# A change to a kernel

A Trainium2 kernel in raw Bass. Each change is traced through the code before it is run; then its result is given, and at the end why.

## The inputs

From the reference program:

~~~python
D_MODEL = 1024
BATCH = 1
SEQ = 1024
DEPTH = 1
DEC_BATCH = 8
DEC_SEQ = 1
PAST_LEN = 512
PAGE_SIZE = 128
R_HEADS = 4
R_DK = 128
R_DV = 256
R_CHUNK = 128
R_ROT_BASE = 10000.0
A_HEADS = 4
A_DQ = 64
A_DV = 2 * A_DQ
A_QBLOCK = 128
ROPE_THETA = 500000.0
ROT_DIM = A_DQ // 4
R_QK_W = R_HEADS * R_DK
R_V_W = R_HEADS * R_DV
A_QK_W = A_HEADS * 2 * A_DQ
A_V_W = A_HEADS * A_DV
_IN_SIZES = (R_QK_W, R_QK_W, R_V_W, A_QK_W, A_QK_W, A_V_W, D_MODEL, D_MODEL)
IN_COLS = sum(_IN_SIZES)
IN_SPLITS = tuple(int(s) for s in np.cumsum(_IN_SIZES)[:-1])
P_HEADS = 8
P_NKEYS = 128
P_NEXPERTS = P_NKEYS * P_NKEYS
P_DKEY = 256
P_TOPK = 16
P_TOKBLOCK = 128
NORM_EPS = 1e-6
SUBLN_EPS = 1e-5
kernel_name = 'retention_diffattn_peer_hybrid_step'
_drawn_inputs = setup_inputs
def setup_inputs(seed: int = 0) -> dict:
    key = jax.random.key(seed)
    ks = jax.random.split(key, 24)
    f32 = jnp.float32
    n_pages = PAST_LEN // PAGE_SIZE
    n_pool = (DEC_BATCH * n_pages * 5) // 4
    def nrm(k, shape, scale):
        return jax.random.normal(k, shape, f32) * scale
    def gain(k, shape):
        return 1.0 + 0.01 * jax.random.normal(k, shape, f32)
    page_table = jax.random.permutation(ks[5], n_pool)[:DEC_BATCH * n_pages].reshape(DEC_BATCH, n_pages).astype(jnp.int32)
    return {
        'x_prompt': nrm(ks[0], (BATCH, SEQ, D_MODEL), 1.0),
        'x_sample': nrm(ks[1], (DEC_BATCH, DEC_SEQ, D_MODEL), 1.0),
        'state_ret': nrm(ks[2], (DEPTH, DEC_BATCH, R_HEADS, R_DK, R_DV), 0.5),
        'cache_k': nrm(ks[3], (DEPTH, n_pool, PAGE_SIZE, A_HEADS, 2 * A_DQ), 1.0),
        'cache_v': nrm(ks[4], (DEPTH, n_pool, PAGE_SIZE, A_HEADS, A_DV), 1.0),
        'page_table': page_table,
        'g_mix': gain(ks[6], (DEPTH, D_MODEL)),
        'w_in': nrm(ks[7], (DEPTH, D_MODEL, IN_COLS), D_MODEL ** -0.5),
        'lam_q1': nrm(ks[8], (DEPTH, A_DQ), 0.1),
        'lam_k1': nrm(ks[9], (DEPTH, A_DQ), 0.1),
        'lam_q2': nrm(ks[10], (DEPTH, A_DQ), 0.1),
        'lam_k2': nrm(ks[11], (DEPTH, A_DQ), 0.1),
        'g_subln': gain(ks[12], (DEPTH, A_DV)),
        'w_br_ret': nrm(ks[13], (DEPTH, R_V_W, D_MODEL), R_V_W ** -0.5),
        'w_br_att': nrm(ks[14], (DEPTH, A_V_W, D_MODEL), A_V_W ** -0.5),
        'w_out': nrm(ks[15], (DEPTH, D_MODEL, D_MODEL), D_MODEL ** -0.5),
        'g_ffn': gain(ks[16], (DEPTH, D_MODEL)),
        'w_query': nrm(ks[17], (DEPTH, D_MODEL, P_HEADS * P_DKEY), D_MODEL ** -0.5),
        'sub_keys': nrm(ks[18], (DEPTH, P_HEADS, 2, P_NKEYS, P_DKEY // 2), (P_DKEY // 2) ** -0.5),
        'expert_u': nrm(ks[19], (DEPTH, P_NEXPERTS, D_MODEL), D_MODEL ** -0.5),
        'expert_v': nrm(ks[20], (DEPTH, P_NEXPERTS, D_MODEL), 0.5),
        'g_final': gain(ks[21], (D_MODEL,)),
    }
def setup_inputs(seed=0):
    import zlib
    import numpy as np
    out = dict(_drawn_inputs(seed))
    spreads = {}
    factors = {'lam_k1': 3.374, 'lam_q2': 3.456, 'g_subln': 65.031, 'g_final': 161.74, 'g_ffn': 18.113}
    for name, (base, spread) in spreads.items():
        noise = np.random.default_rng([zlib.crc32(name.encode()), seed]).standard_normal(out[name].shape)
        drawn = base * np.exp(spread * noise) if base else spread * noise
        out[name] = __import__('jax').numpy.asarray(drawn.astype(out[name].dtype))
    for name, factor in factors.items():
        out[name] = (out[name] * factor).astype(out[name].dtype)
    return out
~~~

## The kernel

This version passes the check below. Parts that the changes do not touch are left out, as marked.

~~~python
from contextlib import ExitStack
import numpy as np
import concourse.bass as bass
from concourse import mybir
from concourse.alu_op_type import AluOpType as ALU
F32 = mybir.dt.float32
F32R = mybir.dt.float32r
U32 = mybir.dt.uint32
I32 = mybir.dt.int32
ACT = mybir.ActivationFunctionType
AX_X = mybir.AxisListType.X
ds = bass.ds
P = 128
# ... lines 14 to 26 left out
PH, NK, TOPK = 8, 128, 16
# ... lines 28 to 34 left out
PICKS = PH * TOPK
# ... lines 36 to 50 left out
class Numbers:
    KEPT, STAGES = 52, (48, 48)
    def __init__(self, nc):
        self.nc, first = nc, min(nc.free_semaphores)
        self.all = range(first, first + self.KEPT + sum(self.STAGES))
# ... lines 56 to 77 left out
    def block(self, last=False):
        return self.enter_context(self.nc.Block(no_gpsimd_drain=not last))
class Memory:
# ... lines 81 to 83 left out
    def place(self, name, shape, first, last=None, dt=F32, top=False):
        last = first if last is None else last
        size = -(-int(np.prod(shape[1:])) * 4 // 32) * 32
        taken = sorted((lo, hi) for lo, hi, f, l in self.placed if f <= last and first <= l)
# ... lines 88 to 96 left out
        self.placed.append((lo, lo + size, first, last))
        self.last = lo
# ... lines 99 to 145 left out
class Lookup:
    BATCH = 2
    SLOTS = 7
    def __init__(self, nc, a, mem, numbers, h_dram, z_dram, sum_dram, first):
        self.nc, self.a, self.h_dram, self.z_dram, self.sum_dram = nc, a, h_dram, z_dram, sum_dram
        def keep(name, shape, first, dt=F32):
            return mem.place("lk_" + name, shape, first, FINAL, dt, top=True)
        self.ids, self.ids_s = keep("ids", [P, LT, PICKS], first - 1, U32), keep("ids_s", [P, PH], first, U32)
        self.gates, self.gates_s = keep("gates", [P, LT, PH, TOPK], first - 1), keep("gates_s", [P, PH], first)
        self.w = keep("weights", [P, 2, PICKS], first)
        self.z, self.sums = keep("z2_rows", [P, 2, D], first), keep("sums", [P, 2, D], first)
        self.slot = keep("rows", [P, self.SLOTS, 2 * D], first)
# ... lines 158 to 318 left out
def norm_phase(nc, a, ps, ident, mem, half, lam, ahead):
    with Scope(nc) as ctx:
# ... lines 321 to 358 left out
        def _(dve):
            link = Chain(dve, s_step)
            for i, u, it, t, lo, rows in tiles:
# ... lines 362 to 374 left out
                nc.vector.tensor_tensor(
                    half.columns(half.z, t, rows),
                    ps[:, 2 * u:2 * u + 2, :].rearrange("p b (c r) -> p (b c) r", r=P)[:, :, 0:rows],
                    gain[:, :].unsqueeze(2).to_broadcast([P, KD, rows]), ALU.mult).then_inc(kept[u], 1)
# ... lines 379 to 397 left out
def retention_phase(nc, a, ps, ident, mem, half, state, rows_s, ahead, look):
    M, T0, PROJ, W = len(half.whole), half.t0, WR // BANK, half.w_ret
    HAS_ROWS = M < len(half.tiles)
    HEAD, TAIL = 4, 1
    with Scope(nc) as ctx:
# ... lines 403 to 428 left out
        SCALE = float(RDK) ** -0.5
        log_decay = np.log(1.0 - 2.0 ** (-5.0 - np.arange(RH)))
        g_chunk = [float(np.exp(x * P)) for x in log_decay]
        NLINK = 5
# ... lines 433 to 531 left out
        def _(dve):
            def rotate(t, rows, out, base):
# ... lines 534 to 537 left out
                cb = cosr[0:rows, t:t + 1, :].to_broadcast([rows, 2 * RH, 64])
                sb_ = sinr[0:rows, t:t + 1, :].to_broadcast([rows, 2 * RH, 64])
# ... lines 540 to 547 left out
            def tile_rotate(t):
                rotate(t, P, rot[:, :, :, :], t * NLINK)
                dve.wait_ge(rotated, t + 1)
                nc.vector.tensor_tensor(kd[:, :, :], rot[:, RH:, :, :].rearrange("p h f two -> p h (f two)"),
                                        kdec[:, :].unsqueeze(2).to_broadcast([P, RH, P]),
                                        ALU.mult).then_inc(k_dec_ready, 1)
            def chunk(t):
# ... lines 555 to 581 left out
                nc.vector.tensor_tensor(rn[:, :, :], ps[:, 4:6, :].rearrange("p b (h e) -> p (b h) e", h=2),
                                        st[:, 3, :].unsqueeze(2).to_broadcast([P, RH, RDV]),
# ... lines 584 to 638 left out
def attention_projection(nc, a, ps, ident, mem, half, kT_dram, rows_s, ahead, look):
    M, T0, LO, HI = len(half.whole), half.t0, half.t0 * P, half.end * P
    HAS_ROWS = M < len(half.tiles)
# ... lines 642 to 644 left out
    with Scope(nc) as ctx:
# ... lines 646 to 725 left out
        def _(dve):
            def rotate(t, rows, out, x):
                dve.wait_ge(projected, t + 1)
                dve.wait_ge(copied, t + 1)
                cb = cosa[0:rows, t:t + 1, :].to_broadcast([rows, NG, 8])
                sb_ = sina[0:rows, t:t + 1, :].to_broadcast([rows, NG, 8])
# ... lines 732 to 774 left out
def attention_phase(nc, a, ps, ident, mem, half, lam, ahead, look):
    KT, VA = half.KT, half.VA
    with Scope(nc) as ctx:
# ... lines 778 to 786 left out
        first, M = half.whole[0][0], len(half.whole)
# ... lines 788 to 797 left out
        SC = float(ADQ) ** -0.5
        steps = [(first + m, h) for m in range(M) for h in range(AH)]
# ... lines 800 to 815 left out
        def _(pe):
            def scores(s, c):
# ... lines 818 to 821 left out
                for b in range(0, nk, BANK):
                    w = min(BANK, nk - b)
                    last = nc.tensor.matmul(ps[:, 2 * c + b // BANK, 0:w],
                                            half.q[c * ADQ:(c + 1) * ADQ, h, (t - first) * P:(t - first + 1) * P],
# ... lines 826 to 836 left out
            def values(s):
                t, h = steps[s]
                pe.wait_ge(kept, s + 1)
                m = t - first
# ... lines 841 to 863 left out
        def _(dve):
# ... lines 865 to 895 left out
            for s, (t, h) in enumerate(steps):
# ... lines 897 to 901 left out
                if t > first and h == 2:
                    square_tile(t - first - 1)
# ... lines 904 to 912 left out
            inv = st[:, 3, :, :].rearrange("p t h -> p (t h)").unsqueeze(2)
            for t in range(M):
                q = slice(t * AH, (t + 1) * AH)
                nc.vector.tensor_tensor(flat[:, q, :], flat[:, q, :], inv[:, q, :].to_broadcast([P, AH, ADV]),
                                        ALU.mult).then_inc(normed, 1)
            for m in range(M):
                dve.wait_ge(out_turned, m + 1)
                nc.vector.tensor_scalar(half.columns(half.a, first + m), ps[:, m, :].rearrange("p (h l) -> p h l", h=AH),
                                        gain[:, 0:1], 1.0 - LAM_INIT, ALU.mult, ALU.mult).then_inc(out_stored, 1)
        @block.scalar
        def _(act):
# ... lines 924 to 947 left out
            for s, (t, h) in enumerate(steps):
# ... lines 949 to 953 left out
                if t > first and h == 1:
                    keep_out(t - first - 1)
# ... lines 956 to 960 left out
def sample_phase(nc, a, ps, ident, mem, half, rows_s, lam):
    J = NS * RH
    R = 2 * J
    with Scope(nc) as ctx:
# ... lines 965 to 1008 left out
        SCALE, SC = float(RDK) ** -0.5, float(ADQ) ** -0.5
        gamma = [float(np.exp(np.log(1.0 - 2.0 ** (-5.0 - h)))) for h in range(RH)]
# ... lines 1011 to 1138 left out
        def _(dve):
# ... lines 1140 to 1200 left out
            nc.vector.scalar_tensor_tensor(
                out=o2[:, :, :], in0=ps[0:R, 3, :].rearrange("p (h e) -> p h e", h=AH), scalar=st[:, 5:6],
                in1=sel[:, 2 + NS:].unsqueeze(2).to_broadcast([R, AH, ADV]), op0=ALU.mult,
# ... lines 1204 to 1211 left out
            nc.vector.tensor_tensor(osq[:, :, :], o3[:, :, :], ost[:, 3, :].unsqueeze(2).to_broadcast([NS, AH, ADV]),
# ... lines 1213 to 1224 left out
        ready, gated, mult, merged = (sem(n) for n in ("products_ready", "gates_ready", "gated", "merged"))
# ... lines 1226 to 1391 left out
def routing_phase(nc, a, ps, ident, mem, half, following, ahead, look, picks, gs_dram, is_dram):
    MT, TW = len(half.whole), half.width
    NTT = MT
    HAS_ROWS = MT < len(half.tiles)
    HR = PH * NS
    UNITS = PH + HAS_ROWS
    NHT = NTT * PH + HAS_ROWS
    HEAD = 2 if half.index else 0
    with Scope(nc) as ctx:
# ... lines 1401 to 1407 left out
        gt = (sb("gates", [P, NHT, TOPK]) if picks else
              look.gates[:, t0:t0 + MT, :, :].rearrange("p t h k -> p (t h) k"))
        sc, sc2 = sb("scores", [P, 2, NTT, NK]), sb("scores_rest", [P, NTT, NK])
        v = sb("best", [P, 2, NTT, TOPK])
        vi = sb("best_index", [P, 2, NTT, TOPK], U32)
        vf = sb("best_index_f", [P, 2, NTT, TOPK])
        R = TOPK // 2
# ... lines 1415 to 1417 left out
        pos, prc = sb("pos", [P, NTT, TOPK], U32), sb("pos_row_column", [P, 2, NTT, TOPK], U32)
        prcf, ranks = sb("pos_row_column_f", [P, 2, NTT, TOPK]), sb("ranks", [P, 2, NTT, TOPK])
        index = sb("index_by_rank", [P, 2, NTT, TOPK])
        flag = sb("flag", [P, 2, NTT, TOPK])
        hot = sb("rank_onehots", [P, 2 * NTT, TOPK, TOPK])
        it_i, it_f = sb("iota_i", [P, TOPK], I32), sb("iota_f", [P, TOPK])
        best = sb("best_sums", [P, NTT, TOPK])
        top = sb("top", [P, NHT, TOPK])
        tij = sb("top_ij", [P, 2 * NTT, PH, TOPK])
        sub = ex = sb("shifted", [P, NHT, TOPK])
        if HAS_ROWS:
            row_q, row_ij = sb("row_queries", [P, 2, PH, HR]), sb("row_ij", [P, 2, TOPK])
            row_ids = sb("sample_row_ids", [HR, TOPK], U32)
# ... lines 1431 to 1446 left out
        pos_ready, decoded, pool_chain = sem("pos_ready"), sem("ranks_ready"), sem("pool_chain")
        hots_ready, picked, looked_up = sem("onehots_ready"), sem("onehots_times_index"), sem("looked_up")
        shifted, exped, gates_ready, turned, kept = (sem(n) for n in (
            "shifted", "exped", "gates_ready", "turned", "kept"))
        ids_ready, sample_out, sample_in = sem("ids_ready"), sem("sample_picks_stored"), sem("sample_picks_loaded")
        GROUPS = [(lo, min(lo + 4, NTT)) for lo in range(0, NTT, 4)]
        NG = len(GROUPS)
        blocks = half.blocks
        TB = max(hi - lo for lo, hi in blocks)
        NEGBIG = -3.0e38
        NLINK = 2 * 4 + 1 + 5
        NDECODE = 4
        assert not HAS_ROWS or (NG == 1 and len(half.blocks) == 1)
        def unit_tiles(h):
            return NTT if h < PH else 1
        def both_halves(buf, h):
            if h < PH:
                return buf[:, :, :, :].rearrange("p c t k -> p (c t) k")
            return buf[:, :, 0, :]
        block = ctx.block()
        @block.sync
        def _(sp):
            def next_rows(pair):
                for i, t, lo, rows in pair:
                    if i >= 2:
                        sp.wait_ge(nx_turned[i % 2], 1)
                    sp.dma_start(nx[0:rows, i % 2, :], a["x"][lo:lo + rows, :]).then_inc(nx_in[i % 2], 16)
            if following:
                next_rows(npairs[0])
                sp.dma_start(ngain[:, :], a["g_mix"]).then_inc(ngain_in, 16)
            for n in range(WB, 2 * PH):
                sp.wait_ge(q_ready[(n - WB) % 2], (n - WB) // 2 + 1)
                ahead.load_query(sp, half, n)
                if following and n == 13:
                    next_rows(npairs[1])
            if following:
                for b in range(following.banks_early):
                    ahead.load_ret(sp, following, b)
            if not HAS_ROWS:
                return
            sp.wait_ge(gates_ready, 1)
            sp.dma_start(gs_dram, gt[0:HR, NTT * PH, :]).then_inc(sample_out, 16)
            sp.wait_ge(ids_ready, 1)
            sp.dma_start(is_dram, row_ids[:, :]).then_inc(sample_out, 16)
            sp.wait_ge(sample_out, 32)
            for scratch, buf in ((gs_dram, look.gates_s), (is_dram, look.ids_s)):
                sp.dma_start(buf[:, :], scratch.rearrange("(h s) k -> (s k) h", s=NS),
                             allow_slow_non_contiguous=True).then_inc(sample_in, 16)
            sp.wait_ge(sample_in, 32)
        @block.gpsimd
        def _(pool):
            nc.gpsimd.iota(it_i[:, :], pattern=[[1, TOPK]], base=0, channel_multiplier=0).then_inc(zeroed, 1)
            if following:
                nc.gpsimd.memset(neps[:, :], EPS).then_inc(nst_ready, 1)
                nc.gpsimd.memset(nst[:, :, :], 1.0).then_inc(nst_ready, 1)
            if HAS_ROWS:
                nc.gpsimd.memset(row_q[:, :, :, :], 0.0).then_inc(zeroed, 1)
            pool.wait_ge(zeroed, 1 + HAS_ROWS)
            nc.gpsimd.tensor_copy(it_f[:, :], it_i[:, :]).then_inc(it_ready, 1)
            pool.wait_ge(it_ready, 1)
            if HEAD:
                look.on_pool(pool, HEAD)
            def carry():
                nc.gpsimd.tensor_tensor(pool_carrier[:, :], it_f[:, 0:1], it_f[:, 0:1], ALU.mult)
            for h in range(UNITS):
                nt = unit_tiles(h)
                step = Chain(pool, pool_chain, h * NDECODE)
                pool.wait_ge(pos_ready, h + 1)
                if h:
                    pool.wait_ge(picked, h)
                row, col = prcf[:, 0, 0:nt, :], prcf[:, 1, 0:nt, :]
                carry()
                nc.gpsimd.tensor_copy(index[:, :, 0:nt, :], vf[:, :, 0:nt, :])
                step(nc.gpsimd.tensor_copy(prcf[:, :, 0:nt, :], prc[:, :, 0:nt, :]))
                carry()
                nc.gpsimd.tensor_scalar(flag[:, 0, 0:nt, :], row, float(LASTROW), None, ALU.is_equal)
                nc.gpsimd.tensor_scalar(flag[:, 1, 0:nt, :], row, 1.0, float(R), ALU.is_equal, ALU.mult)
                step(nc.gpsimd.tensor_scalar(ranks[:, 0, 0:nt, :], row, -1.0, 0.0, ALU.add, ALU.max))
                step(nc.gpsimd.tensor_tensor(flag[:, 0, 0:nt, :], flag[:, 0, 0:nt, :], col, ALU.mult))
                nc.gpsimd.tensor_tensor(ranks[:, 0, 0:nt, :], ranks[:, 0, 0:nt, :], flag[:, 0, 0:nt, :], ALU.add)
                step(nc.gpsimd.tensor_tensor(ranks[:, 1, 0:nt, :], col, flag[:, 0, 0:nt, :], ALU.subtract))
# ... lines 1528 to 1533 stand in the diff
                                        .to_broadcast([P, 2 * nt, TOPK, TOPK]), ALU.mult).then_inc(picked, 1)
        @block.tensor
        def _(pe):
            def queries(h, c):
                w = (2 * h + c) % WB
                pe.wait_ge(ahead.query[w], 16 * (len(range(w, 2 * PH, WB)) * half.index + (2 * h + c) // WB + 1))
                if h:
                    pe.wait_ge(q_kept[c], h)
                for b, (lo, hi) in enumerate(blocks):
                    for k in range(KD):
                        last = nc.tensor.matmul(ps[:, 3 * c + b, 0:hi - lo], wq[:, w, k, :], half.z[:, k, lo:hi],
                                                start=(k == 0), stop=(k == KD - 1))
                last.then_inc(q_ready[c], 1)
            def scores(h, c):
                pe.wait_ge(q_kept[c], h + 1)
                for n, (lo, hi) in enumerate(GROUPS):
                    m = 2 * NG * h + NG * c + n
                    if m >= 2:
                        pe.wait_ge(s_kept, m - 1)
                    for t in range(lo, hi):
                        r = half.tiles[t][2]
                        last = nc.tensor.matmul(ps[0:r, 6 + m % 2, (t - lo) * NK:(t - lo + 1) * NK],
                                                qT[:, c, t * P:t * P + r],
                                                sk[:, 2 * h + c, :],
                                                start=True, stop=True)
                    last.then_inc(s_ready, 1)
            queries(0, 0)
            pe.wait_ge(ahead.sub_keys, 16 * (half.index + 1))
            scores(0, 0)
            queries(0, 1)
            scores(0, 1)
            def turn_next(pair):
                for i, t, lo, rows in pair:
                    u = i % 2
                    pe.wait_ge(nx_scaled, i + 1)
                    for c in range(KD):
                        last = nc.tensor.transpose(ps[:, 1 + 3 * u + c // 4, (c % 4) * P:(c % 4) * P + rows],
                                                   nx[0:rows, u, c * P:(c + 1) * P], ident[0:rows, 0:rows])
                    last.then_inc(nx_turned[u], 1)
            for h in range(1, PH):
                queries(h, 0)
                queries(h, 1)
                scores(h, 0)
                scores(h, 1)
                if following and h == 4:
                    turn_next(npairs[0])
            if following:
                pe.wait_ge(nx_kept, 2)
                turn_next(npairs[1])
            if HAS_ROWS:
                pe.wait_ge(rows_padded, 2 * PH)
                for c in range(2):
                    pe.wait_ge(s_kept, 2 * PH + c - 1)
                    for h in range(PH):
                        last = nc.tensor.matmul(ps[0:HR, 6 + c, 0:NK], row_q[:, c, h, :], sk[:, 2 * h + c, :],
                                                start=(h == 0), stop=(h == PH - 1))
                    last.then_inc(s_ready, 1)
            if not picks:
                return
            for n, src in enumerate((tij[:, 0:NTT], tij[:, NTT:2 * NTT])):
                if n == 0:
                    pe.wait_ge(looked_up, PH)
                    pe.wait_ge(s_kept, 2 * NG * UNITS)
                for t in range(MT):
                    last = nc.tensor.transpose(ps[:, n, t * P:(t + 1) * P],
                                               src[:, t, :, :].rearrange("p h k -> p (h k)"), ident[:, :])
                last.then_inc(turned, 1)
            pe.wait_ge(gates_ready, 1)
            for t in range(MT):
                last = nc.tensor.transpose(ps[:, 2, t * P:(t + 1) * P],
                                           gt[:, t * PH:(t + 1) * PH, :].rearrange("p h k -> p (h k)"), ident[:, :])
            last.then_inc(turned, 1)
        @block.scalar
        def _(act):
            if HEAD:
                look.on_act(act, HEAD)
            if HAS_ROWS:
                act.wait_ge(zeroed, 2)
            def keep_queries(h, c):
                act.wait_ge(q_ready[c], h + 1)
                if h:
                    act.wait_ge(s_ready, 2 * NG * h - NG + NG * c)
                if HAS_ROWS:
                    nc.scalar.activation(row_q[:, c, h, h * NS:(h + 1) * NS], ps[:, 3 * c, MT * P:MT * P + NS],
                                         ACT.Copy).then_inc(rows_padded, 1)
                nc.scalar.activation(qT[:, c, :].rearrange("p (b n) -> p b n", n=TB),
                                     ps[:, 3 * c:3 * c + len(blocks), 0:TB], ACT.Copy).then_inc(q_kept[c], 1)
            def keep_scores(h, c):
                if h:
                    act.wait_ge(s_used[c], h)
                for n, (lo, hi) in enumerate(GROUPS):
                    m = 2 * NG * h + NG * c + n
                    act.wait_ge(s_ready, m + 1)
                    nc.scalar.activation(
                        sc[:, c, lo:hi, :],
                        ps[:, 6 + m % 2, 0:(hi - lo) * NK].rearrange("p (t n) -> p t n", n=NK),
                        ACT.Copy).then_inc(s_kept, 1)
            def square_next(pair):
                for i, t, lo, rows in pair:
                    act.wait_ge(nx_in[i % 2], 16 * (i // 2 + 1))
                    if i:
                        act.wait_ge(nx_sq, i)
                    nc.scalar.activation(ps[0:rows, 1:3, :].rearrange("p b n -> p (b n)"), nx[0:rows, i % 2, :],
                                         ACT.Square, accum_out=nst[0:rows, 0, i:i + 1]).then_inc(nx_sq, 1)
                lo, hi = pair[0][0], pair[-1][0] + 1
                act.wait_ge(nx_sq, hi)
                nc.scalar.activation(nst[:, 1, lo:hi], nst[:, 0, lo:hi], ACT.Sqrt, scale=1.0 / D,
                                     bias=neps[:, 0:1]).then_inc(nx_root, 1)
            def scale_next(n, pair):
                act.wait_ge(nx_inv, n + 1)
                for i, t, lo, rows in pair:
                    nc.scalar.activation(nx[0:rows, i % 2, :], nx[0:rows, i % 2, :], ACT.Copy,
                                         scale=nst[0:rows, 2, i:i + 1]).then_inc(nx_scaled, 1)
            def keep_next(pair):
                for i, t, lo, rows in pair:
                    act.wait_ge(nx_turned[i % 2], i // 2 + 1)
                    to = following.columns(following.z, t, rows)
                    for c in range(KD):
                        last = nc.scalar.activation(to[:, c, :], ps[:, 1 + 3 * (i % 2) + c // 4,
                                                                    (c % 4) * P:(c % 4) * P + rows],
                                                    ACT.Copy, scale=ngain[:, c:c + 1])
                    last.then_inc(nx_kept, 1)
            keep_queries(0, 0)
            keep_scores(0, 0)
            keep_queries(0, 1)
            keep_scores(0, 1)
            if following:
                act.wait_ge(nst_ready, 2)
                act.wait_ge(ngain_in, 16)
                square_next(npairs[0])
            for h in range(1, PH):
                keep_queries(h, 0)
                keep_queries(h, 1)
                keep_scores(h, 0)
                keep_scores(h, 1)
                if following and h == 3:
                    scale_next(0, npairs[0])
                if following and h == 4:
                    keep_next(npairs[0])
                if following and h == 6:
                    square_next(npairs[1])
            if following:
                scale_next(1, npairs[1])
                keep_next(npairs[1])
            if HAS_ROWS:
                for c in range(2):
                    act.wait_ge(s_used[c], PH)
                    act.wait_ge(s_ready, 2 * PH + c + 1)
                    nc.scalar.activation(sc[0:HR, c, 0, :], ps[0:HR, 6 + c, 0:NK], ACT.Copy).then_inc(s_kept, 1)
            act.wait_ge(shifted, 1)
            nc.scalar.activation(ex[:, :, :].rearrange("p n k -> p (n k)"),
                                 sub[:, :, :].rearrange("p n k -> p (n k)"), ACT.Exp).then_inc(exped, 1)
            for n, dst in enumerate((picks[1], picks[2], picks[0]) if picks else ()):
                act.wait_ge(turned, n + 1)
                nc.scalar.activation(dst[:, :], ps[:, n, 0:MT * P], ACT.Copy).then_inc(kept, 1)
        @block.vector
        def _(dve):
# ... lines 1691 to 1706 stand in the diff
                                        hot[:, 0:2 * unit_tiles(h), :, :], AX_X, ALU.add).then_inc(looked_up, 1)
            def head(h, first):
                link, nt = Chain(dve, chain, h * NLINK), unit_tiles(h)
                def carry():
                    nc.vector.memset(carrier[:, :], 0.0)
                def top16(val, idx, src, rest):
                    for t in range(nt):
                        last = nc.vector.max(val(t)[:, 0:8], src(t))
                    link(last)
                    carry()
                    for t in range(nt):
                        nc.vector.max_index(idx(t)[:, 0:8], val(t)[:, 0:8], src(t))
                        last = nc.vector.match_replace(rest(t), val(t)[:, 0:8], src(t), NEGBIG)
                    link(last)
                    carry()
                    for t in range(nt):
                        last = nc.vector.max(val(t)[:, 8:16], rest(t))
                    link(last)
                    carry()
                    for t in range(nt):
                        last = nc.vector.max_index(idx(t)[:, 8:16], val(t)[:, 8:16], rest(t))
                    return last
                for c in range(2):
                    dve.wait_ge(s_kept, 2 * NG * h + NG * (c + 1))
                    carry()
# ... lines 1732 to 1739 stand in the diff
                    return v[:, c, 0:nt, lo:hi]
                nc.vector.tensor_tensor(cs[:, 0:nt, 0:2 * R], half(1, 0, TOPK),
                                        half(0, 0, 1).to_broadcast([P, nt, TOPK]), ALU.add)
                nc.vector.tensor_tensor(cs[:, 0:nt, LASTROW * R:NSUM], half(0, R, TOPK),
                                        half(1, 0, 1).to_broadcast([P, nt, R]), ALU.add)
                link(nc.vector.tensor_tensor(
                    cs[:, 0:nt, 2 * R:LASTROW * R].rearrange("p t (i j) -> p t i j", j=R),
                    half(0, 1, R).unsqueeze(3).to_broadcast([P, nt, R - 1, R]),
                    half(1, 0, R).unsqueeze(2).to_broadcast([P, nt, R - 1, R]), ALU.add))
                carry()
                link(top16(lambda t: best[:, t, :], lambda t: pos[:, t, :], lambda t: cs[:, t, :],
                           lambda t: cs2[:, t, :]))
                nc.vector.tensor_scalar(prc[:, 0, 0:nt, :], pos[:, 0:nt, :], 3, None, ALU.logical_shift_right)
                nc.vector.tensor_scalar(prc[:, 1, 0:nt, :], pos[:, 0:nt, :], R - 1, None, ALU.bitwise_and
                                        ).then_inc(pos_ready, 1)
                to = top[:, h:NTT * PH:PH, :] if h < PH else top[:, NTT * PH:, :]
                link(nc.vector.tensor_copy(to, best[:, 0:nt, :]))
                if not first:
                    look_up(h - 1)
                assert link.n == NLINK, link.n
            def invert_next(n, pair):
                lo, hi = pair[0][0], pair[-1][0] + 1
                dve.wait_ge(nx_root, n + 1)
                nc.vector.reciprocal(nst[:, 2, lo:hi], nst[:, 1, lo:hi]).then_inc(nx_inv, 1)
            head(0, True)
            for h in range(1, UNITS):
                head(h, False)
                if following and h == 2:
                    invert_next(0, npairs[0])
            if following:
                invert_next(1, npairs[1])
# ... lines 1771 to 1777 stand in the diff
            nc.vector.tensor_tensor(gt[:, :, :], ex[:, :, :], sm[:, 1, :].unsqueeze(2).to_broadcast([P, NHT, TOPK]),
                                    ALU.mult).then_inc(gates_ready, 1)
            look_up(UNITS - 1)
            dve.wait_ge(looked_up, UNITS)
            dve.wait_ge(gates_ready, 1)
            if HAS_ROWS:
                nc.vector.scalar_tensor_tensor(out=row_ids[:, :], in0=row_ij[0:HR, 0, :], scalar=float(NK),
                                               in1=row_ij[0:HR, 1, :], op0=ALU.mult, op1=ALU.add
                                               ).then_inc(ids_ready, 1)
            if not picks:
                nc.vector.scalar_tensor_tensor(
                    out=look.ids[:, t0:t0 + MT, :].rearrange("p t k -> p (t k)"),
                    in0=tij[:, 0:MT, :, :].rearrange("p t h k -> p (t h k)"), scalar=float(NK),
                    in1=tij[:, NTT:NTT + MT, :, :].rearrange("p t h k -> p (t h k)"), op0=ALU.mult, op1=ALU.add)
def gate_phase(nc, a, ps, mem, picks, g_dram, ahead):
    gT, iT, jT = picks
    with Scope(nc) as ctx:
        def sb(n, shape, dt=F32):
            return mem.place("ga_" + n, shape, GATES, dt=dt)
        def sem(n):
            return ctx.sem("ga_" + n)
        GT = 8
        HT = P // 2
        PER = HT // GT
        SETS = 3
        stage = sb("stage", [P, 2, NK, HT])
        io_i = sb("iota_i", [P, NK], I32)
        io = ps[:, 6, 0:NK]
        oi, oj = sb("onehot_i", [P, SETS, GT, NK]), sb("onehot_j", [P, SETS, GT, NK])
        io_ready = sem("iota_ready")
        hot_i, hot_j, weighed, done, kept = (sem(n) for n in (
            "onehots_i_ready", "onehots_j_ready", "weighed", "products_done", "kept"))
        out = ahead.gates_stored
        steps = range(2 * DT * PER)
        block = ctx.block()
        @block.gpsimd
        def _(pool):
            nc.gpsimd.iota(io_i[:, :], pattern=[[1, NK]], base=0, channel_multiplier=0).then_inc(io_ready, 1)
            for n in steps:
                s, col = n % SETS, n * GT
                pool.wait_ge(hot_i, n + 1)
                nc.gpsimd.tensor_tensor(oi[:, s, :, :], oi[:, s, :, :],
                                        gT[:, col:col + GT].unsqueeze(2).to_broadcast([P, GT, NK]),
                                        ALU.mult).then_inc(weighed, 1)
        @block.vector
        def _(dve):
            dve.wait_ge(io_ready, 1)
            nc.vector.tensor_copy(io, io_i[:, :]).then_inc(io_ready, 1)
            dve.wait_ge(io_ready, 2)
            def onehots(hot, index, col, ready):
                nc.vector.tensor_tensor(hot, io.unsqueeze(1).to_broadcast([P, GT, NK]),
                                        index[:, col:col + GT].unsqueeze(2).to_broadcast([P, GT, NK]),
                                        ALU.is_equal).then_inc(ready, 1)
            for n in steps:
                s, col = n % SETS, n * GT
                if n >= SETS:
                    dve.wait_ge(done, n - SETS + 1)
                onehots(oi[:, s, :, :], iT, col, hot_i)
                onehots(oj[:, s, :, :], jT, col, hot_j)
        @block.tensor
        def _(pe):
            for n in steps:
                s = n % SETS
                pe.wait_ge(hot_j, n + 1)
                pe.wait_ge(weighed, n + 1)
                if n >= SETS:
                    pe.wait_ge(kept, n - SETS + 1)
                for k in range(GT):
                    last = nc.tensor.matmul(ps[:, 2 * s + k // 4, (k % 4) * NK:(k % 4 + 1) * NK], oj[:, s, k, :],
                                            oi[:, s, k, :], start=True, stop=True)
                last.then_inc(done, 1)
        @block.scalar
        def _(act):
            for n in steps:
                s, part, local = n % SETS, n // PER, n % PER * GT
                act.wait_ge(done, n + 1)
                if part >= 2 and local == 0:
                    act.wait_ge(out[part % 2], 16 * (part // 2))
                nc.scalar.activation(stage[:, part % 2, :, local:local + GT].rearrange("p i t -> p t i"),
                                     ps[:, 2 * s:2 * s + 2, :].rearrange("p b (t i) -> p (b t) i", i=NK),
# ... lines 1858 to 1983 left out
def final_phase(nc, a, ps, ident, mem, accT, look, h_dram, sum_dram):
    NTT = NT + 1
# ... lines 1986 to 2134 left out
~~~

## The check

Each version is built for the chip and then run in the instruction-level simulator with its race detector on. The run must end, and the outputs must be finite and agree with the reference within bounds. A version can fail by a data race, a semaphore race, a deadlock, NaN or inf, wrong values, a read of memory that it has not written, or a refusal by the build. The simulator fills memory that was never written with NaN and refuses most reads of bytes that still belong to an earlier tile.

## Change 1, to the kernel above

~~~diff
--- before.py
+++ after.py
@@ -1528,6 +1528,14 @@
                 nc.gpsimd.tensor_tensor(ranks[:, 1, 0:nt, :], ranks[:, 1, 0:nt, :], flag[:, 1, 0:nt, :], ALU.add
                                         ).then_inc(decoded, 1)
                 assert step.n == NDECODE, step.n
+                pool.wait_ge(decoded, h + 1)
+                if h:
+                    pool.wait_ge(looked_up, h)
+                nc.gpsimd.tensor_tensor(
+                    hot[:, 0:2 * nt, :, :],
+                    both_halves(ranks, h).unsqueeze(3).to_broadcast([P, 2 * nt, TOPK, TOPK]),
+                    it_f[:, :].unsqueeze(1).unsqueeze(1).to_broadcast([P, 2 * nt, TOPK, TOPK]), ALU.is_equal
+                    ).then_inc(hots_ready, 1)
                 pool.wait_ge(hots_ready, h + 1)
                 nc.gpsimd.tensor_tensor(hot[:, 0:2 * nt, :, :], hot[:, 0:2 * nt, :, :],
                                         both_halves(index, h).unsqueeze(2)
@@ -1691,16 +1699,6 @@
             if HEAD:
                 look.on_dve(dve, HEAD)
             dve.wait_ge(it_ready, 1)
-            def onehots(h):
-                nt = unit_tiles(h)
-                dve.wait_ge(decoded, h + 1)
-                if h:
-                    dve.wait_ge(looked_up, h)
-                nc.vector.tensor_tensor(
-                    hot[:, 0:2 * nt, :, :],
-                    both_halves(ranks, h).unsqueeze(3).to_broadcast([P, 2 * nt, TOPK, TOPK]),
-                    it_f[:, :].unsqueeze(1).unsqueeze(1).to_broadcast([P, 2 * nt, TOPK, TOPK]), ALU.is_equal
-                    ).then_inc(hots_ready, 1)
             def look_up(h):
                 dve.wait_ge(picked, h + 1)
                 nc.vector.tensor_reduce(tij[:, :, h, :] if h < PH else row_ij[:, :, :],
@@ -1732,8 +1730,6 @@
                     last = top16(lambda t: v[:, c, t, :], lambda t: vi[:, c, t, :], lambda t: sc[:, c, t, :],
                                  lambda t: sc2[:, t, :])
                     last.then_inc(s_used[c], 1)
-                    if c == 0 and not first:
-                        onehots(h - 1)
                     dve.wait_ge(s_used[c], h + 1)
                     link(nc.vector.tensor_copy(vf[:, c, 0:nt, :], vi[:, c, 0:nt, :]))
                 def half(c, lo, hi):
@@ -1771,7 +1767,6 @@
             last_links = Chain(dve, chain, UNITS * NLINK)
             nc.vector.tensor_tensor(sub[:, :, :], top[:, :, :], top[:, :, 0:1].to_broadcast([P, NHT, TOPK]),
                                     ALU.subtract).then_inc(shifted, 1)
-            onehots(UNITS - 1)
             dve.wait_ge(exped, 1)
             last_links(nc.vector.tensor_reduce(sm[:, 0, :], ex[:, :, :], AX_X, ALU.add))
             last_links(nc.vector.reciprocal(sm[:, 1, :], sm[:, 0, :]))
~~~

### Trace

1. The hunks, in order.
 - Pool loop, after `assert step.n == NDECODE`: adds `pool.wait_ge(decoded, h + 1)`, `pool.wait_ge(looked_up, h)` for h > 0, and an `is_equal` `tensor_tensor` on Pool from `ranks` and `it_f` into `hot[:, 0:2 * nt]`, incrementing `hots_ready`.
 - DVE: removes `def onehots(h)`, with its waits on `decoded` and `looked_up` and its write of `hot`.
 - `head`: removes `if c == 0 and not first: onehots(h - 1)`.
 - Tail: removes `onehots(UNITS - 1)` before `dve.wait_ge(exped, 1)`.

2. Operands of the added instruction. `hot`, `ranks` and `it_f` are all placed by `sb`, so they are in SBUF; the Trainium skill's GPSIMD page bars only PSUM. The access shapes are those the DVE instruction had. `it_f` is written by Pool and covered by `pool.wait_ge(it_ready, 1)`. No allocation changes.

3. Is `ranks` complete when Pool reads it? The last decode instruction increments `decoded`, and the new wait needs h + 1: 1 at h = 0, 4 at h = 3. The earlier `ranks[:, 0]` add is followed by a `step(...)` instruction and that last add, all on Pool and on the same partitions. The GPSIMD page has each core keep its own 16 partitions and take its instructions in turn, so no core reads another core's output. This read is in order.

4. Is `hot` free for rewriting at trip h? Trip h first waits `picked` >= h, which finishes the previous multiply, and then `looked_up` >= h, which finishes the DVE reduction of h - 1. After the write, `pool.wait_ge(hots_ready, h + 1)` holds the multiply. The reuse of `hot` is guarded on both sides.

5. Can the new Pool wait on `looked_up` form a cycle? At h = 1 Pool needs `pos_ready` 2, `picked` 1 and `looked_up` 1. `head(1)` on DVE issues its `pos_ready` increment first, then `look_up(0)`, which needs `picked` 1 from Pool trip 0. Trip 0 needs only `pos_ready` 1. A middle trip, h = 4, needs `looked_up` 4 from `look_up(3)` in `head(4)`, which needs `picked` 4 from trip 3. On the last trip, h = UNITS - 1, the reduction of UNITS - 2 occurs in `head(UNITS - 1)`, and the tail `look_up(UNITS - 1)` then waits `picked` UNITS. Every wait points back to earlier work; there is no cycle.

6. What else did the removed waits order? `onehots(h - 1)` ran inside `head(h)` at c == 0, and its `decoded` wait demanded h. It stood before `link(nc.vector.tensor_copy(vf[:, c, 0:nt, :], vi[:, c, 0:nt, :]))`. Pool trip h - 1 reads that same `vf` in `nc.gpsimd.tensor_copy(index[:, :, 0:nt, :], vf[:, :, 0:nt, :])`, and reads `prc` in the copy to `prcf`. Both reads precede the `decoded` increment, so the old wait made DVE hold until they were done.

7. Does another wait still order `vf`? Take h = 1. Pool trip 0 reads `vf` after `pos_ready` 1, issued in `head(0)`. DVE then copies `best` to `top`; since `first` is true, `head(0)` has no `look_up`. In `head(1)` DVE waits `s_kept` 2·NG·1 + NG, from ACT, and `s_used[0]` 2, from itself, then overwrites `vf[:, 0]`. ACT's `keep_scores` waits on `s_used` and `s_ready`; PE's `scores` waits on `q_kept` and `s_kept`. None of these comes from Pool's trip 0. The `Chain` body is not printed, but `link` is built on `chain`, advanced by DVE's NLINK instructions, while Pool uses `pool_chain`.

8. A middle trip, h = 4: before `head(4)`, DVE's latest Pool wait is `look_up(2)` in `head(3)`, `picked` >= 3. That covers Pool trips 0 to 2. Trip 3 reads the `vf` written in `head(3)`, and nothing makes `head(4)` wait for that read. The wait for `picked` 4 is in `look_up(3)`, after the `vf` overwrite.

9. `prc` has the same gap: `head(4)` writes it before `look_up(3)`, while trip 3's `prc` to `prcf` copy need not have run. At the first head with HEAD = 2, Pool runs `look.on_pool` before its loop, which can further delay trip 0.

10. The tail removal closes: `look_up(UNITS - 1)` waits `picked` UNITS, and no later head overwrites `vf`. `gt`, `sm` and `row_ij` keep their waits.

11. Weighing: no illegal operand, cycle or double-fed semaphore was found. Even if Pool usually reads in time, the write-after-read pairs on `vf`, met first in `head(1)`, and then on `prc` have no ordering edge. The expected first failure is a data race between Pool's `index` copy and DVE's `vf` copy; wrong values would only be a consequence.

Verdict before the run: it fails with a data race (chance of passing: 5 in 100).

### Result

The version was refused by the build.

~~~text
AssertionError: tensor_tensor on nc.gpsimd: is_equal with in0 dt.float32, in1 dt.float32 and out dt.float32 has no Pool-engine datapath: with a floating-point out the Pool engine runs only pow, or add, subtract and mult on floating-point inputs (neuron-cc: NCC_IBIR766 "the Pool engine only supports pow/add/subtract/mult for float TensorTensor", or NCC_IXCG966 / NCC_IXCG083 when in0 is a 32- or 64-bit integer); use nc.vector.tensor_tensor
  line 2124, in kernel: build(nc, aps)
  line 312, in build: routing_phase(nc, a, ps, ident, mem, p, following, ahead, look, picks if p is C else None, gs_dram, is_dram)
  line 1496, in routing_phase: @block.gpsimd
[cut]
~~~

## Trying a fix

The build refuses a Pool `tensor_tensor` with `is_equal` on float32 inputs and output. The only such instruction is the one change 1 adds, writing `hot` from `ranks` and `it_f`; the message names `@block.gpsimd`, and the neighbouring comparisons are `tensor_scalar`. Step 2 checked memory and shapes, not the operation. The one-hots must come from operations Pool accepts: subtract `it_f`, then compare with 0.0 by `tensor_scalar`, as `flag` already does. The in-place pair needs a completion wait between its halves, so `hots_ready` rises twice per trip, to 2h + 1 and 2h + 2. The gap of steps 6 to 9 is real too: `head(h)` overwrites `vf` and `prc` without waiting for trip h - 1. A DVE wait for `decoded` >= h, where `onehots(h - 1)` stood, restores that edge.

~~~diff
--- before.py
+++ after.py
@@ -1535,7 +1535,10 @@
                     hot[:, 0:2 * nt, :, :],
                     both_halves(ranks, h).unsqueeze(3).to_broadcast([P, 2 * nt, TOPK, TOPK]),
-                    it_f[:, :].unsqueeze(1).unsqueeze(1).to_broadcast([P, 2 * nt, TOPK, TOPK]), ALU.is_equal
+                    it_f[:, :].unsqueeze(1).unsqueeze(1).to_broadcast([P, 2 * nt, TOPK, TOPK]), ALU.subtract
                     ).then_inc(hots_ready, 1)
-                pool.wait_ge(hots_ready, h + 1)
+                pool.wait_ge(hots_ready, 2 * h + 1)
+                nc.gpsimd.tensor_scalar(hot[:, 0:2 * nt, :, :], hot[:, 0:2 * nt, :, :], 0.0, None, ALU.is_equal
+                                        ).then_inc(hots_ready, 1)
+                pool.wait_ge(hots_ready, 2 * h + 2)
                 nc.gpsimd.tensor_tensor(hot[:, 0:2 * nt, :, :], hot[:, 0:2 * nt, :, :],
                                         both_halves(index, h).unsqueeze(2)
@@ -1731,4 +1734,6 @@
                                  lambda t: sc2[:, t, :])
                     last.then_inc(s_used[c], 1)
+                    if c == 0 and not first:
+                        dve.wait_ge(decoded, h)
                     dve.wait_ge(s_used[c], h + 1)
                     link(nc.vector.tensor_copy(vf[:, c, 0:nt, :], vi[:, c, 0:nt, :]))
~~~

Both operations fall within what the message and the existing `flag` lines allow, and small whole-number ranks subtract exactly. Each `hots_ready` step is waited before the next. The `decoded` wait orders both old reads before `vf` and `prc` are rewritten; trip h - 1 needs only `pos_ready` h and `looked_up` h - 1, both issued earlier, so no cycle arises. The residual risk is another Pool restriction or an order hidden in left-out lines. Chance of passing: 87 in 100.

The patched version passed the check.

The run confirms that the patched version builds and passes; it was not run on a chip. The patch cures the fault and keeps the one-hots on Pool, at the cost of one more Pool instruction and wait per trip. No run tested the `decoded` wait alone, so its need is not proven; it could also stand before `last = top16(...)`. The forecast's "needs only" is false: for h > 1, trip h - 1 also waits for `picked` h - 1, from Pool itself.

## Why change 1 failed

The rule stands in the message: with a floating-point output, a Pool `tensor_tensor` runs only pow, or add, subtract and mult on floating-point inputs. Before the change the comparison ran on `nc.vector`, where the kernel built. The `decoded` wait inside `onehots(h - 1)` also kept Pool's reads of `vf` and `prc` ahead of the next head's writes.

On a chip. The build refuses this version, so no program exists and nothing reaches a chip.

The trace in hindsight. Step 2 went wrong in "the Trainium skill's GPSIMD page bars only PSUM". Its sentence on the access shapes is true but does not settle legality. The step checked memory and shape, and assumed that an ALU operation legal on `nc.vector.tensor_tensor` is legal on `nc.gpsimd.tensor_tensor`. The printed code gave a warning: in the kernel before the change, the visible Pool `tensor_tensor` calls use only `ALU.mult`, `ALU.add` and `ALU.subtract`, while Pool's comparisons go through `tensor_scalar`. Step 11 repeated the error with "no illegal operand". Its "expected first failure", and the verdict after it, named a data race, which was the wrong kind of failure: the build stopped first.

Steps 6 to 9 found a second fault, the lost `decoded` wait ahead of the overwrites of `vf` and `prc`. The printed waits support it, but the body of `Chain` is left out and no run showed the fault, since the build stopped first. In the patched version `dve.wait_ge(decoded, h)` stands in the old place, so that version does not have it.

To carry over. When an elementwise instruction moves from the Vector engine to Pool, check the ALU operation and dtypes for that instruction form on Pool, not only its memory and shapes: a float `tensor_tensor` with `is_equal` is refused where `tensor_scalar` with `is_equal` builds. List the waits of the removed block as well, since other buffers may rely on them.
